# A change to a kernel

A Trainium2 kernel in raw Bass. Each change is traced through the code before it is run; then its result is given, and at the end why.

## The inputs

From the reference program:

~~~python
D_MODEL = 2048
BATCH = 1
SEQ = 256
DEPTH = 2
HEAD_DIM = 64
A_Q_HEADS = D_MODEL // (2 * HEAD_DIM)
A_KV_HEADS = 2
A_WINDOW = 128
B_HEADS = D_MODEL // (2 * HEAD_DIM)
C_HEADS = D_MODEL // HEAD_DIM
C_PAIRS = ((128, 1), (512, 4), (2048, 16))
BLOCK = 128
D_FF = ((8 * D_MODEL // 3 + 255) // 256) * 256
N_EVEN = (DEPTH + 1) // 2
N_ODD = DEPTH // 2
EVEN_IN = (A_Q_HEADS + 2 * A_KV_HEADS + 3 * B_HEADS) * HEAD_DIM
EVEN_OUT = (A_Q_HEADS + B_HEADS) * HEAD_DIM
ODD_IN = 3 * C_HEADS * HEAD_DIM
ODD_OUT = C_HEADS * HEAD_DIM
RMS_EPS = 1e-6
kernel_name = 'hybrid_swa_sink_stickbreak_dilated'
_drawn_inputs = setup_inputs
def setup_inputs(seed: int = 0) -> dict:
    key = jax.random.key(seed)
    ks = jax.random.split(key, 15)
    def normal(k, shape, scale):
        return jax.random.normal(k, shape, jnp.float32) * scale
    out_scale = (2.0 * DEPTH) ** -0.5
    return {
        'x': normal(ks[0], (BATCH, SEQ, D_MODEL), 1.0),
        'attn_norm': 1.0 + normal(ks[1], (DEPTH, D_MODEL), 0.1),
        'ffn_norm': 1.0 + normal(ks[2], (DEPTH, D_MODEL), 0.1),
        'even_w_in': normal(ks[3], (N_EVEN, D_MODEL, EVEN_IN), D_MODEL ** -0.5),
        'even_q_norm': 1.0 + normal(ks[4], (N_EVEN, HEAD_DIM), 0.1),
        'even_k_norm': 1.0 + normal(ks[5], (N_EVEN, HEAD_DIM), 0.1),
        'even_sinks': normal(ks[6], (N_EVEN, A_Q_HEADS), 0.5),
        'even_w_out': normal(ks[7], (N_EVEN, EVEN_OUT, D_MODEL), EVEN_OUT ** -0.5 * out_scale),
        'odd_w_in': normal(ks[8], (N_ODD, D_MODEL, ODD_IN), D_MODEL ** -0.5),
        'odd_q_norm': 1.0 + normal(ks[9], (N_ODD, HEAD_DIM), 0.1),
        'odd_k_norm': 1.0 + normal(ks[10], (N_ODD, HEAD_DIM), 0.1),
        'odd_w_out': normal(ks[11], (N_ODD, ODD_OUT, D_MODEL), ODD_OUT ** -0.5 * out_scale),
        'ffn_w_gate': normal(ks[12], (DEPTH, D_MODEL, D_FF), D_MODEL ** -0.5),
        'ffn_w_up': normal(ks[13], (DEPTH, D_MODEL, D_FF), D_MODEL ** -0.5),
        'ffn_w_down': normal(ks[14], (DEPTH, D_FF, D_MODEL), D_FF ** -0.5 * out_scale),
    }
def setup_inputs(seed=0):
    import zlib
    import numpy as np
    out = dict(_drawn_inputs(seed))
    spreads = {}
    factors = {'even_q_norm': 6.21,
     'even_k_norm': 5.646,
     'even_sinks': 23.683,
     'odd_q_norm': 4.162,
     'odd_k_norm': 4.096}
    for name, (base, spread) in spreads.items():
        noise = np.random.default_rng([zlib.crc32(name.encode()), seed]).standard_normal(out[name].shape)
        drawn = base * np.exp(spread * noise) if base else spread * noise
        out[name] = __import__('jax').numpy.asarray(drawn.astype(out[name].dtype))
    for name, factor in factors.items():
        out[name] = (out[name] * factor).astype(out[name].dtype)
    return out
~~~

## The kernel

This version passes the check below. Parts that the changes do not touch are left out, as marked.

~~~python
from contextlib import ExitStack, contextmanager
import numpy as np
import concourse.bass as bass
from concourse import mybir
F32 = mybir.dt.float32
F32R = mybir.dt.float32r
U16 = mybir.dt.uint16
ALU = mybir.AluOpType
ACT = mybir.ActivationFunctionType
AX_X = mybir.AxisListType.X
P = 128
HD = 64
GROUP = 8
NB = 512
CHUNK = 4 * NB
HALF = CHUNK // 2
RAW = 4
SPLIT = 4
AHEAD = 3
EPS = 1e-6
NEG = -1e30
PLAIN_Q, PLAIN_K = -1, -2
S384 = 3 * P
PAIRS = GROUP // 2
FOUR = (0, 1, 2, 3)
GROUPS_A = ((4, 7, 11, 14, 17, 21, 24, 27, 31, 34, 37), (0, 1, 2, 3, 4, 5, 6, 7), 3, 7)
FIRST_B = ((39, 42, 45, 48, 51, 54), FOUR, 2, 0)
SLOTS24 = ((1, 5, 9, 13, 17, 21), FOUR, 2, 6)
TURN_A = (7, 9, 11, 12, 14, 16, 17, 19)
TURN24 = (5, 7, 9, 11)
class Count:
    def __init__(self):
        self.c, self.per, self.i = 0, 0, None
    def past(self, n):
        return self.i is not None or self.c >= n
    def value(self, more=0, unit=1):
        at = (self.c + more) * unit
        return at if self.i is None else self.i * (self.per * unit) + at
    def slot(self, ring, more=0):
        assert self.per % ring == 0
        return (self.c + more) % ring
    def turn(self, ring, more=0, plus=0, unit=1):
        at = ((self.c + more) // ring + plus) * unit
        return at if self.i is None else self.i * (self.per // ring * unit) + at
class Counts:
    def __init__(self):
        self.half = Count()
        self.chunk = Count()
        self.x = Count()
        self.xT = Count()
        self.rms = Count()
        self.norm = Count()
        self.qkT = Count()
        self.pair = Count()
        self.hT = Count()
        self.kt = Count()
        self.sets = [Count(), Count()]
    @contextmanager
    def loop(self, eng, rounds, sets=(0, 0), **per):
        known = {"half": self.half, "chunk": self.chunk, "norm": self.norm, "qkT": self.qkT, "pair": self.pair,
                 "hT": self.hT, "kt": self.kt}
        every = [(v, per.get(k, 0)) for k, v in known.items()] + list(zip(self.sets, sets))
        start = [v.c for v, _ in every]
        with eng.Fori(0, rounds) as i:
            for v, k in every:
                v.i, v.per = (i, k) if k else (None, 0)
            yield i
            for (v, k), c in zip(every, start):
                assert v.c == c + k, (v.c, c, k)
                v.i, v.c, v.per = None, c + rounds * k, 0
# ... lines 71 to 111 left out
def decoder_kernel(nc, widths, x_in, attn_norm, ffn_norm, even_w_in, even_q_norm, even_k_norm, even_sinks,
                   even_w_out, odd_w_in, odd_q_norm, odd_k_norm, odd_w_out, w_gate, w_up, w_down,
                   consts, bias_in, out):
    _, SEQ, D = x_in.shape
    FF = w_gate.shape[2]
    MT = SEQ // P
    KT = D // P
    JB = D // NB
    FB = FF // NB
    FK = FF // P
    NA = even_sinks.shape[1]
    NC = D // HD
    CG = NC // GROUP
    assert MT == 2 and KT == 16 and JB == 4 and NA == 2 * GROUP and FF % NB == 0
    AQ, AK = NA * HD, 2 * HD
# ... lines 127 to 130 left out
    BIG = ("b_keep", "b_mask", "tri", "ones")
    CONSTS = len(widths) - 1 - len(BIG) + 8 + 1
    HALVES = 4 + 8 * 8 + 2 * 4 * 8 + 3 * CG * 8 + 2 * (2 * FB * 8 + FK * 2)
    BQ = AQ + 2 * AK
    with ExitStack() as ctx:
        def sb(name, shape, dt, stack=ctx):
            return stack.enter_context(nc.sbuf_tensor(name, shape, dt))
        def sem(name):
            return ctx.enter_context(nc.semaphore(name))
# ... lines 140 to 155 left out
        oT_lo = sb("oT_lo", [P, KT, SEQ], F32R)
        q_nat = sb("q_nat", [P, MT, NB], F32)
        k_nat = sb("k_nat", [P, MT, NB], F32)
        v_nat = sb("v_nat", [P, MT, NB], F32)
# ... lines 160 to 174 left out
        msq = sb("msq", [P, MT], F32)
        rstd = sb("rstd", [P, MT], F32)
        hsum = sb("hsum", [P, MT * GROUP], F32)
        hrstd = sb("hrstd", [P, MT * GROUP], F32)
        smax = sb("smax", [P, 2, 2], F32)
        nmax = sb("nmax", [P, 2, 2], F32)
        den = sb("den", [P, 2, 2], F32)
        sink_e = sb("sink_e", [P, 2, 2], F32)
        rden = sb("rden", [P, 2, 2], F32)
        acc = [ctx.enter_context(nc.psum_tensor(f"acc{i}", [P, NB], F32)) for i in range(4)]
        work_all = ctx.enter_context(nc.psum_tensor("work", [P, 4, NB], F32))
        work = [work_all[:, i, :] for i in range(4)]
        down_bank = [work[0:2], acc[0:2], work[2:4], acc[2:4]]
        raw_loaded = [sem(f"raw_loaded{i}") for i in range(RAW)]
        first_loaded = sem("first_loaded")
        const_loaded = sem("const_loaded")
        big_loaded = sem("big_loaded")
        x_loaded = [sem(f"x_loaded{j}") for j in range(JB)]
        gain_loaded = sem("gain_loaded")
        bias_loaded = [sem(f"bias_loaded{i}") for i in range(2)]
        hi_ready = sem("hi_ready")
        lo_ready = sem("lo_ready")
        half_used = sem("half_used")
        acc_free = [sem(f"acc_free{i}") for i in range(2)]
        gainT_done = sem("gainT_done")
        gains_ready = sem("gains_ready")
        x_ready = sem("x_ready")
        xT_done = sem("xT_done")
        xhi_ready = sem("xhi_ready")
        xT_ready = sem("xT_ready")
        sumsq_ready = sem("sumsq_ready")
# ... lines 206 to 241 left out
        result_ready = sem("result_ready")
        stored = sem("stored")
        def xT_banks(j, pair):
            return (work[0:2], work[2:4], acc[0:2])[j % 2 if pair is None else pair]
        def heads_view(t):
            return t.rearrange("p m (h d) -> p (m h) d", d=HD)
        k_dup = k_nat[:, 0, :].rearrange("p (m n) -> p m n", m=MT)
        def score_banks(j, kind):
            b0 = 0 if kind == "soft" else 2 * (j % 2)
            return work_all[:, b0:b0 + 2, 0:S384]
        def out_banks(j, kind):
            b0 = 2 if kind == "soft" else 2 * (j % 2)
            return work_all[:, b0:b0 + 2, S384:NB]
        def both(t):
            return t.unsqueeze(1).broadcast_to([P, 2, S384])
        def taken_out(eng, n):
            for free, taken in zip(acc_free, n.sets):
                if taken.past(1):
                    eng.wait_ge(free, taken.value())
        def walk(eng, e):
            n = Counts()
            e.n = n
            norm_a = e.norm_a
            def half(**what):
                e.half(**what)
                n.half.c += 1
            def evacuate(dst, acc_set):
                e.evacuate(dst, acc_set)
                n.sets[acc_set].c += 1
            def xT(gain, j, needs=None, pair=None):
                e.xT(gain, j, needs, pair)
                n.xT.c += 1
            def norm_b(t):
                e.norm_b(t)
                n.norm.c += 1
            def qkT(src, dst, gain):
                e.qkT(src, dst, gain)
                n.qkT.c += 1
            def attend(slots, k, kind, kt0, layer_c=None, kv=None):
                for what, j, gone in steps_at(slots, k, kind):
                    e.attend(what, j, gone, kind, kt0, layer_c, kv)
                if k == slots[0][-1] + 1:
                    n.pair.c += sum(v is not None for v in slots[1])
            def block(acc_set, src=(xT_hi, xT_lo), extra=None, first=False, added=None):
                x0 = n.xT.c // JB * JB if n.xT.c % JB else n.xT.c - JB
                for k in range(8):
                    half(src=src, kts=(2 * k, 2 * k + 1), acc_set=acc_set, start=k == 0, stop=k == 7,
                         needs=(xT_ready, x0 + k // 2 + 1) if first else None, added=added)
                    if extra:
                        extra(k)
            def residual(banks):
                e.residual(banks)
                n.x.c += 1
            def down_residual(j, behind=0):
                e.down_residual(j, behind)
                n.x.c += 1
            def rms(step):
                if 0 <= step < JB:
                    e.squares(step)
                if step == JB:
                    e.rms()
                    n.rms.c += 1
            def out_projection(gain, kind, layer_c):
# ... lines 305 to 308 left out
                for j in range(JB):
                    for cc in range(last):
                        half(src=src, kts=(2 * cc, 2 * cc + 1), acc_set=j % 2, start=cc == 0, stop=cc == last - 1,
                             needs=(oT_ready, p0 + 2 * cc + 2))
                        if k == 0 and kind == "stick":
                            qkT(q_nat, qT, PLAIN_Q)
                            qkT(k_nat, kT, PLAIN_K)
                        attend(SLOTS24, k, kind, 3 * 4, layer_c)
# ... lines 317 to 327 left out
            def feed_forward(layer):
                x0 = n.x.c
                def with_gate(k):
                    if k == 1:
                        xT(2 + layer, 3, x0)
                    rms(k - 2)
# ... lines 334 to 339 left out
                def hidden(j, k):
                    if k == 1:
                        e.hidden_words()
                    if k == 3:
                        e.hidden_turn()
                    if k == 7:
                        e.hidden(j)
                        n.hT.c += 1
                def ff_block(j, extra=None):
                    block(0, extra=lambda k: hidden(j, k))
                    e.gate(0)
                    n.sets[0].c += 1
                    block(1, extra=extra)
                    e.up(1)
                    n.sets[1].c += 1
                def stage(kt, slot):
                    e.stage(kt, slot)
                    n.kt.c += 1
                with n.loop(eng, FB - 2, half=16, sets=(1, 1), hT=1) as j:
                    ff_block(j)
                ff_block(FB - 2, lambda k: stage(0, 0) if k == 5 else None)
                def rows(at, tiles=4, start=False):
                    for t in range(tiles):
                        half(down=0, stage=t, start=start and t == 0)
                        if start:
                            hidden(FB - 1, 2 * t)
                        stage(at + t + 1, (t + 1) % 4)
                        half(down=1, stage=t, start=start and t == 0)
                        if start:
                            hidden(FB - 1, 2 * t + 1)
                rows(0, start=True)
                with n.loop(eng, FK // 4 - 2, half=8, kt=4) as j:
                    rows(j * 4 + 4)
                rows(FK - 4, tiles=2)
                x0 = n.x.c
                stage(FK - 1, 3)
                half(down=0, stage=2, staged_since=1)
                half(down=0, stage=3, stop=True)
                down_residual(0)
                down_residual(1)
                half(down=1, stage=2)
                if layer == 0:
                    xT(1, 0, x0 + 2, pair=2)
                half(down=1, stage=3, stop=True)
                down_residual(2)
                if layer == 0:
                    xT(1, 1, x0 + 2, pair=0)
                else:
                    down_residual(3)
            e.begin()
            xT(0, 0)
            e.first_split(0)
            xT(0, 1)
            for k in range(1, AHEAD):
                e.first_split(k)
            def with_a_queries(k):
                if k in (1, 3):
                    xT(0, 2 + k // 2)
                rms(k - 3)
            block(1, extra=with_a_queries, first=True)
            evacuate(q_nat, 1)
            for k in range(4):
                half(src=(xT_hi, xT_lo), kts=range(4 * k, 4 * k + 4), acc_set=0, start=k == 0, stop=k == 3,
                     width=2 * P)
                if k == 2:
                    norm_a(q_nat)
            e.evacuate_kv(0)
            n.sets[0].c += 1
            def layer0(t):
                if t == 0:
                    norm_b(q_nat)
                if t == 1:
                    norm_a(k_dup)
                if t == 2:
                    norm_b(k_dup)
                if t == 3:
                    qkT(k_dup, kT, 1)
                    qkT(q_nat, qT, 0)
                attend(GROUPS_A, t, "soft", 0, 0, 0)
                if t == 10:
                    norm_a(q_nat)
                if t == 13:
                    norm_b(q_nat)
                if t == 15:
                    qkT(q_nat, qT, 0)
                if t == 17:
                    evacuate(q_nat, 0)
                if t == 38:
                    qkT(q_nat, qT, PLAIN_Q)
                    qkT(k_nat, kT, PLAIN_K)
                    evacuate(v_nat, 0)
                attend(FIRST_B, t, "stick", 8)
            block(1, extra=layer0)
            evacuate(q_nat, 1)
            block(0, extra=lambda k: layer0(8 + k))
            block(1, extra=lambda k: layer0(16 + k))
            evacuate(k_nat, 1)
            block(0, extra=lambda k: layer0(24 + k))
            block(1, extra=lambda k: layer0(32 + k))
            evacuate(q_nat, 1)
            block(0, extra=lambda k: layer0(40 + k))
            evacuate(k_nat, 0)
            block(1, extra=lambda k: layer0(48 + k))
            evacuate(v_nat, 1)
            out_projection(2, "stick", None)
            feed_forward(0)
            x0 = n.x.c
            def with_queries(k):
                if k == 0:
                    down_residual(3, 1)
                if k == 1:
                    xT(1, 2, x0, pair=1)
                if k == 3:
                    xT(1, 3, x0 + 1, pair=0)
                rms(k - 2)
            block(0, extra=with_queries, first=True)
            evacuate(q_nat, 0)
            block(1, extra=lambda k: norm_a(q_nat) if k == 1 else norm_b(q_nat) if k == 3 else None)
            evacuate(k_nat, 1)
            block(0, extra=lambda k: norm_a(k_nat) if k == 1 else norm_b(k_nat) if k == 3 else None)
            evacuate(v_nat, 0)
            qkT(q_nat, qT, 2)
            qkT(k_nat, kT, 3)
            def group(g, b):
                slope0 = g * GROUP + NA
                def at(t):
                    attend(SLOTS24, t, "soft", g * 4, slope0)
                    if t in (12, 19):
                        norm_a(q_nat if t == 12 else k_nat)
                    if t in (16, 22):
                        norm_b(q_nat if t == 16 else k_nat)
                    if t == 21:
                        qkT(q_nat, qT, 2)
                block(b, extra=at)
                evacuate(q_nat, b)
                block(1 - b, extra=lambda k: at(8 + k))
                evacuate(k_nat, 1 - b)
                block(b, extra=lambda k: at(16 + k))
                evacuate(v_nat, b)
                qkT(k_nat, kT, 3)
            for g in range(CG - 1):
                group(g, (g + 1) % 2)
            out_projection(3, "soft", NA + (CG - 1) * GROUP)
            feed_forward(1)
        def nothing(*args, **named):
            return None
        class Steps:
            def __init__(self, begin=nothing, first_split=nothing, half=nothing, evacuate=nothing,
                         evacuate_kv=nothing, xT=nothing, norm_a=nothing, norm_b=nothing, qkT=nothing,
                         attend=nothing, partial=nothing, residual=nothing, down_residual=nothing,
                         squares=nothing, rms=nothing, gate=nothing, up=nothing, hidden_words=nothing,
                         hidden_turn=nothing, hidden=nothing, stage=nothing):
                self.n, self.begin, self.first_split = None, begin, first_split
                self.half, self.evacuate, self.evacuate_kv, self.xT = half, evacuate, evacuate_kv, xT
                self.norm_a, self.norm_b, self.qkT, self.attend = norm_a, norm_b, qkT, attend
                self.partial, self.residual, self.down_residual = partial, residual, down_residual
                self.squares, self.rms = squares, rms
                self.gate, self.up, self.hidden, self.stage = gate, up, hidden, stage
                self.hidden_words, self.hidden_turn = hidden_words, hidden_turn
        block = ctx.enter_context(nc.Block())
        @block.sync
        def _(sp):
            n = Counts()
            def chunk(src, tiles=None):
                if n.chunk.past(RAW):
                    sp.wait_ge(lo_ready, n.chunk.value(1 - RAW, unit=2))
                s = n.chunk.slot(RAW)
                dst = raw[:, s, :]
                if tiles:
                    dst = dst.rearrange("p (t n) -> p t n", t=tiles)
                sp.dma_start(dst, src).then_inc(raw_loaded[s], 16)
                n.chunk.c += 1
            def columns(w, cols, which=range(KT // 4), turn=()):
                wv = w.rearrange("(c t p) n -> c p t n", t=4, p=P)
                for k in which:
                    chunk(wv[k][:, :, cols], 4)
                    if k in turn:
                        turn_weights()
            turned = Count()
            def turn_weights():
                turned.c += 1
                b = (turned.c - 1) % 2
                sp.wait_ge(p_split, turned.c)
                if turned.c > 2:
                    sp.wait_ge(pt_merged, 2 * (turned.c - 2))
                sp.dma_start_transpose(p_wordsT[:, b, :, :, :].rearrange("p w h (k q) -> p (w h k) q", q=P),
                                       p_words[:, b, :, :, :].rearrange("p w h k -> p (w h k)")
                                       ).then_inc(p_turned[b], 16)
                if turned.c + 2 <= bias_in.shape[0]:
                    load_bias(turned.c + 1)
            def load_bias(s):
                if s >= 2:
                    sp.wait_ge(max_made, s - 1)
                sp.dma_start(bias[:, s % 2, :, :], bias_in[s]).then_inc(bias_loaded[s % 2], 16)
            def within(turns, first):
                return [t - first for t in turns if first <= t < first + 4]
            def out_projection(w, turns=()):
                for which in (range(3), [3]):
                    for j in range(JB):
                        first = 3 * j if len(which) == 3 else 12 + j
                        columns(w, slice(j * NB, (j + 1) * NB), which,
                                [k for i, k in enumerate(which) if first + i in turns])
            def feed_forward(layer):
                with n.loop(sp, FB, chunk=8) as j:
                    columns(w_gate[layer], bass.ds(j * NB, NB))
                    columns(w_up[layer], bass.ds(j * NB, NB))
                with n.loop(sp, FK // 4 - 1, chunk=4) as j:
                    for t in range(4):
                        chunk(w_down[layer][bass.ds(j * (4 * P) + t * P, P), :])
                for t in (FK - 4, FK - 3):
                    chunk(w_down[layer][t * P:(t + 1) * P, :])
                rest = w_down[layer][(FK - 2) * P:, :].rearrange("(t p) n -> p t n", p=P)
                for b in range(2):
                    chunk(rest[:, :, b * HALF:(b + 1) * HALF], 2)
            def load_x(j):
                sp.dma_start(x[:, :, j * NB:(j + 1) * NB],
                             x_in[0].rearrange("(m p) n -> p m n", p=P)[:, :, j * NB:(j + 1) * NB]
                             ).then_inc(x_loaded[j], 16)
            sp.dma_start(ident[:, :], consts[:, OFF["ident"]:OFF["ident"] + P]).then_inc(gain_loaded, 16)
            load_x(0)
            first = even_w_in[0].rearrange("(c t p) n -> c p t n", t=2, p=P)
            for h, loaded in enumerate((first_loaded, raw_loaded[0])):
                sp.dma_start(raw[:, 0, h * HALF:(h + 1) * HALF].rearrange("p (t n) -> p t n", t=2),
                             first[h][:, :, 0:NB]).then_inc(loaded, 16)
                if h == 0:
                    load_x(1)
            n.chunk.c += 1
            for k in range(1, KT // 4):
                columns(even_w_in[0], slice(0, NB), [k])
                if k < 3:
                    load_x(k + 1)
            kv = even_w_in[0].rearrange("(c t p) n -> c p t n", t=8, p=P)
            for k in range(2):
                chunk(kv[k][:, :, AQ:AQ + 2 * AK], 8)
            load_bias(0)
            load_bias(1)
            for name in BIG:
                sp.dma_start(c[name][:, :], consts[:, OFF[name]:OFF[name] + widths[name]]).then_inc(big_loaded, 16)
            for i, first in enumerate([NB] + [BQ + t * AQ + g * NB for g in range(2) for t in range(3)]):
                columns(even_w_in[0], slice(first, first + NB), turn=within(TURN_A, 4 * i))
            out_projection(even_w_out[0])
            feed_forward(0)
            for g in range(CG):
                turns = [t for t in TURN24 if t < 12 and g >= 1] + [t - 12 for t in TURN24 if t >= 12 and g >= 2]
                for t in range(3):
                    columns(odd_w_in[0], slice(g * NB + t * D, (g + 1) * NB + t * D), turn=within(turns, 4 * t))
            out_projection(odd_w_out[0], [t - 12 for t in TURN24 if t >= 12] + list(TURN24))
            feed_forward(1)
            for j in range(JB):
                for m in range(MT):
                    sp.wait_ge(result_ready, j * MT + m + 1)
                    sp.dma_start(out[0, m * P:(m + 1) * P, j * NB:(j + 1) * NB],
                                 x[:, m, j * NB:(j + 1) * NB]).then_inc(stored, 16)
            sp.wait_ge(stored, 16 * JB * MT)
        @block.gpsimd
        def _(pool):
            def begin():
                for name in widths:
                    if name not in BIG and name != "ident":
                        pool.dma_start(c[name][:, :],
                                       consts[:, OFF[name]:OFF[name] + widths[name]]).then_inc(const_loaded, 16)
                for col, g in enumerate((even_q_norm, even_k_norm, odd_q_norm, odd_k_norm)):
                    for r in range(2):
                        pool.dma_start(qk_gain[r * HD:(r + 1) * HD, col:col + 1],
                                       g.rearrange("a d -> d a")).then_inc(const_loaded, 16)
                pool.dma_start(sinks[:, :], even_sinks[0:1, :].broadcast_to([P, NA])).then_inc(const_loaded, 16)
                pool.wait_ge(const_loaded, 16 * CONSTS)
            def rms():
                pool.wait_ge(msq_ready, e.n.rms.value(1))
                pool.tensor_tensor(rstd[:, :], msq[:, :], c["half"][:, 0:MT], ALU.pow).then_inc(rstd_ready, 1)
            def norm_b(t):
                pool.wait_ge(hsum_ready, e.n.norm.value(1))
                w = GROUP if t is k_dup else MT * GROUP
                pool.tensor_tensor(hrstd[:, 0:w], hsum[:, 0:w], c["half"][:, 0:w], ALU.pow).then_inc(hrstd_ready, 1)
            e = Steps(begin=begin, rms=rms, norm_b=norm_b)
            walk(pool, e)
        @block.scalar
        def _(act):
            def split(more):
                n = e.n
                if n.half.i is None and n.half.c + more >= HALVES:
                    return
                s, r = n.half.slot(SPLIT, more), n.half.slot(2 * RAW, more)
                if n.half.i is None and n.half.c + more == 0:
                    act.wait_ge(first_loaded, 16)
                else:
                    act.wait_ge(raw_loaded[r // 2], n.half.turn(2 * RAW, more, plus=1, unit=16))
                if n.half.i is not None or n.half.c + more >= SPLIT:
                    act.wait_ge(half_used, n.half.value(more + 1 - SPLIT))
                act.activation(w_hi[:, s, :], raw[:, r // 2, (r % 2) * HALF:(r % 2 + 1) * HALF],
                               ACT.Copy).then_inc(hi_ready, 1)
            def begin():
                for r, g in ((0, attn_norm), (2 * KT, ffn_norm)):
                    act.dma_start(s_buf[r:r + 2 * KT, 0, 0:P],
                                  g.rearrange("l (t p) -> (l t) p", p=P)).then_inc(gain_loaded, 16)
                act.preload_act_table_set("natural_log_exp_and_others")
                act.wait_ge(gainT_done, 1)
                act.activation(gains[:, :], work[3][:, 0:4 * KT], ACT.Copy).then_inc(gains_ready, 1)
                act.wait_ge(gains_ready, 1)
            def evacuate(dst, acc_set):
                n = e.n
                act.wait_ge(half_used, n.half.value())
                act.wait_ge(rstd_ready, n.rms.value())
                if dst is v_nat:
                    act.wait_ge(o_done, n.pair.value())
                elif n.qkT.past(1):
                    act.wait_ge(qkT_done, n.qkT.value())
                for m in range(MT):
                    last = act.activation(dst[:, m, :], acc[2 * acc_set + m][:, :], ACT.Copy, scale=rstd[:, m:m + 1])
                last.then_inc(acc_free[acc_set], 1)
            def evacuate_kv(acc_set):
                act.wait_ge(half_used, e.n.half.value())
                act.wait_ge(rstd_ready, 1)
                for m in range(MT):
                    for g in range(2):
                        for r in range(2):
                            act.activation(k_dup[:, m, (2 * g + r) * HD:(2 * g + r + 1) * HD],
                                           acc[2 * acc_set + m][:, g * HD:(g + 1) * HD], ACT.Copy,
                                           scale=rstd[:, m:m + 1])
                    last = act.activation(v_nat[:, m, 0:AK], acc[2 * acc_set + m][:, AK:2 * AK], ACT.Copy,
                                          scale=rstd[:, m:m + 1])
                last.then_inc(acc_free[acc_set], 1)
            def xT_high(gain, j, needs, pair):
                act.wait_ge(xT_done, e.n.xT.value(1))
                for t in range(4):
                    kt = 4 * j + t
                    last = act.activation(xT_hi[:, kt, :],
                                          xT_banks(j, pair)[t // 2][:, (t % 2) * SEQ:(t % 2 + 1) * SEQ],
                                          ACT.Copy, scale=gains[:, gain * KT + kt:gain * KT + kt + 1])
                last.then_inc(xhi_ready, 1)
            def squares(j):
                n = e.n
                if n.rms.c == 0:
                    act.wait_ge(x_loaded[j], 16)
                else:
                    act.wait_ge(x_ready, n.x.c - JB + j + 1)
# ... lines 676 to 681 left out
                last.then_inc(sumsq_ready, 1)
            def qkT(src, dst, gain):
                act.wait_ge(qkT_done, e.n.qkT.value(1))
                if e.n.qkT.c == 0 and e.n.qkT.i is None:
                    act.wait_ge(qgain_made, 1)
                banks = work[2:4] if dst is kT else work[0:2]
                if src is k_dup:
                    banks = banks[0:1]
                scale = {PLAIN_Q: HD ** -0.5, PLAIN_K: 1.0}[gain] if gain < 0 else qk_gain[:, gain:gain + 1]
                for b, bank in enumerate(banks):
                    last = act.activation(dst[:, 2 * b:2 * b + 2, :].rearrange("p a b -> p (a b)"), bank[:, :],
                                          ACT.Copy, scale=scale)
                last.then_inc(qkT_ready, 1)
            def attend(what, j, gone, kind, kt0, slope, kv):
                n = e.n
                pair = n.pair.value(j + 1)
# ... lines 698 to 736 left out
            def gate(acc_set):
                n = e.n
                act.wait_ge(half_used, n.half.value())
                act.wait_ge(rstd_ready, n.rms.value())
                if n.sets[1].past(1):
                    act.wait_ge(acc_free[1], n.sets[1].value())
                for m in range(MT):
                    last = act.activation(silu_g[:, m, :], acc[2 * acc_set + m][:, :], ACT.Silu,
                                          scale=rstd[:, m:m + 1])
                last.then_inc(acc_free[acc_set], 1)
            def hidden_turn():
                n = e.n
                act.wait_ge(words_ready, n.hT.value(1))
                act.nop(nofuse=True)
                for w in range(2):
                    for m in range(MT):
                        act.dma_start_transpose(wordsT[:, w, :, m * P:(m + 1) * P],
                                                words[:, w, m, :]).then_inc(wordsT_loaded, 16)
            def stage(kt, t):
                n = e.n
                act.wait_ge(hT_ready, n.hT.value())
                if n.kt.past(4):
                    act.wait_ge(half_used, n.half.value(-4))
                act.activation(stage_hi[:, t, :], hT[:, bass.ds(kt, 1), :].rearrange("p a b -> p (a b)"),
                               ACT.Copy).then_inc(shi_ready, 1)
            e = Steps(begin=begin, first_split=split, half=lambda **w: split(AHEAD), evacuate=evacuate,
                      evacuate_kv=evacuate_kv, xT=xT_high, squares=squares, qkT=qkT, attend=attend,
                      gate=gate, hidden_turn=hidden_turn, stage=stage)
            walk(act, e)
        @block.vector
        def _(dve):
            def split(more):
                n = e.n
                if n.half.i is None and n.half.c + more >= HALVES:
                    return
                s, r = n.half.slot(SPLIT, more), n.half.slot(2 * RAW, more)
                dve.wait_ge(hi_ready, n.half.value(more + 1))
                dve.tensor_tensor(w_lo[:, s, :], raw[:, r // 2, (r % 2) * HALF:(r % 2 + 1) * HALF],
                                  w_hi[:, s, :].bitcast(F32), ALU.subtract).then_inc(lo_ready, 1)
            def first_split(k):
                if k < AHEAD - 1:
                    split(k)
            def evacuate_kv(acc_set):
                dve.wait_ge(const_loaded, 16 * CONSTS)
                for col in (0, 2):
                    last = dve.tensor_scalar(qk_gain[:, col:col + 1], qk_gain[:, col:col + 1], HD ** -0.5, None,
                                             ALU.mult)
                last.then_inc(qgain_made, 1)
            def xT_low(gain, j, needs, pair):
                dve.wait_ge(xhi_ready, e.n.xT.value(1))
                for t in range(4):
                    kt = 4 * j + t
                    last = dve.scalar_tensor_tensor(
                        out=xT_lo[:, kt, :], in0=xT_banks(j, pair)[t // 2][:, (t % 2) * SEQ:(t % 2 + 1) * SEQ],
                        scalar=gains[:, gain * KT + kt:gain * KT + kt + 1], in1=xT_hi[:, kt, :].bitcast(F32),
                        op0=ALU.mult, op1=ALU.subtract)
                last.then_inc(xT_ready, 1)
            def rms():
                k = e.n.rms.value(1)
                dve.wait_ge(sumsq_ready, k * JB)
                dve.tensor_reduce(msq[:, :], sumsq[:, :, :], AX_X, ALU.add).then_inc(sum_made, 1)
                dve.wait_ge(sum_made, k)
                dve.tensor_scalar(msq[:, :], msq[:, :], 1.0 / D, EPS, ALU.mult, ALU.add).then_inc(msq_ready, 1)
            def norm_a(t):
                k = e.n.norm.value(1)
                v = heads_view(t)
                w = v.shape[1]
                sqv = sq[:, :, :].rearrange("p m n -> p (m n)")[:, 0:w * HD].rearrange("p (h d) -> p h d", d=HD)
                taken_out(dve, e.n)
                dve.tensor_tensor(sqv, v, v, ALU.mult).then_inc(sq_made, 1)
                dve.wait_ge(sq_made, k)
                dve.tensor_reduce(hsum[:, 0:w], sqv, AX_X, ALU.add).then_inc(hsum_made, 1)
                dve.wait_ge(hsum_made, k)
                dve.tensor_scalar(hsum[:, 0:w], hsum[:, 0:w], 1.0 / HD, EPS, ALU.mult, ALU.add).then_inc(hsum_ready, 1)
            def norm_b(t):
                v = heads_view(t)
                w = v.shape[1]
                dve.wait_ge(hrstd_ready, e.n.norm.value(1))
                dve.tensor_tensor(v, v, hrstd[:, 0:w].unsqueeze(2).broadcast_to([P, w, HD]),
                                  ALU.mult).then_inc(normed, 1)
            def attend(what, j, gone, kind, kt0, slope, kv):
                n = e.n
                pair = n.pair.value(j + 1)
# ... lines 820 to 884 left out
            def partial(banks, j):
                n = e.n
                dve.wait_ge(half_used, n.half.value())
                dve.wait_ge(sumsq_ready, n.rms.value(unit=JB))
                for m in range(MT):
                    xs = x[:, m, j * NB:(j + 1) * NB]
                    last = dve.tensor_tensor(xs, banks[m][:, :], xs, ALU.add)
                last.then_inc(acc_free[j % 2], 1)
            def residual(banks):
                n = e.n
                j = n.x.c % JB
                dve.wait_ge(half_used, n.half.value())
                for s in range(2):
                    dve.wait_ge(acc_free[s], n.sets[s].value())
                for m in range(MT):
                    xs = x[:, m, j * NB:(j + 1) * NB]
                    last = dve.tensor_tensor(xs, banks[m][:, :], xs, ALU.add)
                last.then_inc(x_ready, 1)
# ... lines 903 to 919 left out
            def up(acc_set):
                n = e.n
                dve.wait_ge(half_used, n.half.value())
                dve.wait_ge(acc_free[0], n.sets[0].value())
                if n.hT.past(1):
                    dve.wait_ge(words_ready, n.hT.value())
                for m in range(MT):
                    last = dve.scalar_tensor_tensor(out=hid[:, m, :], in0=acc[2 * acc_set + m][:, :],
                                                    scalar=rstd[:, m:m + 1], in1=silu_g[:, m, :],
                                                    op0=ALU.mult, op1=ALU.mult)
                last.then_inc(acc_free[acc_set], 1)
            def hidden_words():
                n = e.n
                dve.wait_ge(acc_free[1], n.sets[1].value())
                if n.hT.past(1):
                    dve.wait_ge(wordsT_loaded, n.hT.value(unit=4 * 16))
                pairs = hid[:, :, :].rearrange("p m n -> p (m n)").bitcast(U16).rearrange("p (n w) -> p n w", w=2)
                for w in range(2):
                    last = dve.tensor_copy(words[:, w, :, :].rearrange("p m n -> p (m n)"), pairs[:, :, w])
                last.then_inc(words_ready, 1)
            def hidden(j):
                n = e.n
                dve.wait_ge(wordsT_loaded, n.hT.value(1, unit=4 * 16))
                pairs = hT[:, bass.ds(j * 4, 4), :].rearrange("p a q -> p (a q)").bitcast(U16)
                for w in range(2):
                    last = dve.tensor_copy(pairs.rearrange("p (n w) -> p n w", w=2)[:, :, w],
                                           wordsT[:, w, :, :].rearrange("p a q -> p (a q)"))
                last.then_inc(hT_ready, 1)
            def stage(kt, t):
                dve.wait_ge(shi_ready, e.n.kt.value(1))
                dve.tensor_tensor(stage_lo[:, t, :], hT[:, bass.ds(kt, 1), :].rearrange("p a b -> p (a b)"),
                                  stage_hi[:, t, :].bitcast(F32), ALU.subtract).then_inc(slo_ready, 1)
            e = Steps(first_split=first_split, half=lambda **w: split(AHEAD - 1), evacuate_kv=evacuate_kv, xT=xT_low,
                      rms=rms, norm_a=norm_a, norm_b=norm_b, attend=attend, partial=partial,
                      residual=residual, down_residual=down_residual, up=up, hidden_words=hidden_words,
                      hidden=hidden, stage=stage)
            walk(dve, e)
        @block.tensor
        def _(pe):
            scored = Count()
            def begin():
                pe.wait_ge(gain_loaded, 16 * 3)
                pe.transpose(work[3][:, 0:4 * KT], s_buf[0:4 * KT, 0, 0:P],
                             ident[0:4 * KT, 0:4 * KT]).then_inc(gainT_done, 1)
            def three(out_ps, x_hi, x_lo, wh, wl, start, stop):
                pe.matmul(out_ps, x_hi, wh, start=start, stop=False)
                pe.matmul(out_ps, x_hi, wl, start=False, stop=False)
                return pe.matmul(out_ps, x_lo, wh, start=False, stop=stop)
            def half(src=None, kts=None, acc_set=None, start=False, stop=False, width=NB, needs=None,
                     added=None, down=None, stage=None, staged_since=0):
                n = e.n
                s = n.half.slot(SPLIT)
                pe.wait_ge(lo_ready, n.half.value(1))
                if down is None:
                    if start and n.sets[acc_set].past(1):
                        pe.wait_ge(acc_free[acc_set], n.sets[acc_set].value())
                    if start and added is not None:
# ... lines 977 to 979 left out
                    for a, kt in enumerate(kts):
                        wh, wl = (w[:, s, a * width:(a + 1) * width] for w in (w_hi, w_lo))
                        for m in range(MT):
                            rows = slice(m * P, (m + 1) * P)
                            last = three(acc[2 * acc_set + m][:, 0:width], src[0][:, kt, rows], src[1][:, kt, rows],
                                         wh, wl, start and a == 0, stop and a == len(kts) - 1)
                else:
# ... lines 987 to 999 left out
            def four_by_two(src, banks, tiles=4):
                for t in range(tiles):
                    for m in range(MT):
                        at = (t % 2) * SEQ + m * P
                        last = pe.transpose(banks[t // 2][:, at:at + P], src(m, t), ident[:, :])
                return last
            def xT(gain, j, needs, pair):
                n = e.n
                if needs is None:
                    pe.wait_ge(x_loaded[j], 16)
                else:
                    pe.wait_ge(x_ready, needs)
                if n.xT.c >= 2:
                    pe.wait_ge(xT_ready, n.xT.c - 1)
                if n.xT.c == 1:
                    pe.wait_ge(gains_ready, 1)
                four_by_two(lambda m, t: x[:, m, (4 * j + t) * P:(4 * j + t + 1) * P],
                            xT_banks(j, pair)).then_inc(xT_done, 1)
            def qkT(src, dst, gain):
                n = e.n
                if gain < 0:
# ... lines 1021 to 1025 left out
                if dst is qT and scored.c:
                    pe.wait_ge(max_made, scored.c)
                banks = work[2:4] if dst is kT else work[0:2]
                four_by_two(lambda m, t: src[:, m, t * P:(t + 1) * P], banks,
                            2 if src is k_dup else 4).then_inc(qkT_done, 1)
            def attend(what, j, gone, kind, kt0, slope, kv):
                n = e.n
                pair = n.pair.value(j + 1)
                rows = [slice(b * HD, (b + 1) * HD) for b in range(2)]
                if what == "pv":
# ... lines 1036 to 1041 left out
                    pt, o = t_buf if kind == "soft" else p_buf, out_banks(j, kind)
                    for k, m, first, stop in ((0, 1, True, False), (0, 0, True, True), (1, 1, False, True)):
                        for b in range(2):
                            h = 2 * (j % 4) + b if kv is None else j // 4
# ... lines 1046 to 1048 left out
                if (what, kind) == ("mid", "stick"):
# ... lines 1050 to 1052 left out
                    for b in range(2):
                        pe.matmul(banks[:, b, :], c["tri"][:, :], t_buf[:, b, :], start=False, stop=False,
                                  skip_group_check=True)
                        last = pe.matmul(banks[:, b, P:SEQ], c["ones"][:, :], t_buf[:, b, SEQ:S384], start=False,
                                         stop=True, skip_group_check=True)
                    last.then_inc(mid_done, 1)
                if what == "qk" and j % PAIRS == 0:
                    pe.wait_ge(qkT_ready, n.qkT.value())
                    taken_out(pe, n)
                if (what, kind) == ("qk", "soft"):
# ... lines 1063 to 1066 left out
                    key = j if kv is None else j // 4
                    for m, (lo, hi) in ((1, (P, S384)), (0, (0, P))):
                        for b in range(2):
                            last = pe.matmul(work[b][:, lo:hi], qT[rows[b], j % 4, m * P:(m + 1) * P],
                                             kT[rows[b], key, 0:hi - lo], start=True, stop=True)
                    last.then_inc(s_done, 1)
                if (what, kind) == ("qk", "stick"):
                    banks = score_banks(j, kind)
                    for b in range(2):
                        pe.matmul(banks[:, b, 0:SEQ], kT[rows[b], j, 0:P], qT[rows[b], j, :], start=True, stop=False,
                                  skip_group_check=True)
                    for b in range(2):
                        last = pe.matmul(banks[:, b, SEQ:S384], kT[rows[b], j, P:SEQ], qT[rows[b], j, P:SEQ],
                                         start=False, stop=False, skip_group_check=True)
                    last.then_inc(s_done, 1)
            e = Steps(begin=begin, half=half, xT=xT, qkT=qkT, attend=attend)
            walk(pe, e)
_INS = ['x', 'attn_norm', 'ffn_norm', 'even_w_in', 'even_q_norm', 'even_k_norm', 'even_sinks', 'even_w_out',
        'odd_w_in', 'odd_q_norm', 'odd_k_norm', 'odd_w_out', 'ffn_w_gate', 'ffn_w_up', 'ffn_w_down']
def kernel(**inputs):
    import numpy as _np
    import concourse.bacc as _bacc
    from concourse import mybir as _mybir
    from concourse.bass_utils import run_bass_kernel_spmd as _run
    nc = _bacc.Bacc("TRN2", target_bir_lowering=False, num_devices=1)
    consts, widths, bias = make_constants(inputs['even_sinks'].shape[1], inputs['x'].shape[2] // HD)
    arrays, args = {}, []
    for name, a in [(name, inputs[name]) for name in _INS] + [('consts', consts), ('bias', bias)]:
        a = _np.ascontiguousarray(a)
        arrays[f"in_{name}_dram"] = a
        args.append(nc.dram_tensor(f"in_{name}_dram", a.shape, _mybir.dt.from_np(a.dtype), kind="ExternalInput").ap())
    args.append(nc.dram_tensor("out_0_dram", inputs['x'].shape, _mybir.dt.float32, kind="ExternalOutput").ap())
# ... lines 1099 to 1102 left out
~~~

## The check

Each version is built for the chip and then run in the instruction-level simulator with its race detector on. The run must end, and the outputs must be finite and agree with the reference within bounds. A version can fail by a data race, a semaphore race, a deadlock, NaN or inf, wrong values, a read of memory that it has not written, or a refusal by the build. The simulator fills memory that was never written with NaN and refuses most reads of bytes that still belong to an earlier tile.

## Change 1, to the kernel above

~~~diff
--- before.py
+++ after.py
@@ -187,6 +187,7 @@
         down_bank = [work[0:2], acc[0:2], work[2:4], acc[2:4]]
         raw_loaded = [sem(f"raw_loaded{i}") for i in range(RAW)]
         first_loaded = sem("first_loaded")
+        zeros_made = sem("zeros_made")
         const_loaded = sem("const_loaded")
         big_loaded = sem("big_loaded")
         x_loaded = [sem(f"x_loaded{j}") for j in range(JB)]
@@ -254,6 +255,10 @@
             return work_all[:, b0:b0 + 2, S384:NB]
         def both(t):
             return t.unsqueeze(1).broadcast_to([P, 2, S384])
+        def load_x(eng, j):
+            eng.dma_start(x[:, :, j * NB:(j + 1) * NB],
+                          x_in[0].rearrange("(m p) n -> p m n", p=P)[:, :, j * NB:(j + 1) * NB]
+                          ).then_inc(x_loaded[j], 16)
         def taken_out(eng, n):
             for free, taken in zip(acc_free, n.sets):
                 if taken.past(1):
@@ -389,9 +394,11 @@
             e.begin()
             xT(0, 0)
             e.first_split(0)
+            e.first_split(1)
+            e.keep_busy(8)
             xT(0, 1)
-            for k in range(1, AHEAD):
-                e.first_split(k)
+            e.keep_busy(1)
+            e.first_split(2)
             def with_a_queries(k):
                 if k in (1, 3):
                     xT(0, 2 + k // 2)
@@ -484,12 +491,12 @@
         def nothing(*args, **named):
             return None
         class Steps:
-            def __init__(self, begin=nothing, first_split=nothing, half=nothing, evacuate=nothing,
+            def __init__(self, begin=nothing, keep_busy=nothing, first_split=nothing, half=nothing, evacuate=nothing,
                          evacuate_kv=nothing, xT=nothing, norm_a=nothing, norm_b=nothing, qkT=nothing,
                          attend=nothing, partial=nothing, residual=nothing, down_residual=nothing,
                          squares=nothing, rms=nothing, gate=nothing, up=nothing, hidden_words=nothing,
                          hidden_turn=nothing, hidden=nothing, stage=nothing):
-                self.n, self.begin, self.first_split = None, begin, first_split
+                self.n, self.begin, self.keep_busy, self.first_split = None, begin, keep_busy, first_split
                 self.half, self.evacuate, self.evacuate_kv, self.xT = half, evacuate, evacuate_kv, xT
                 self.norm_a, self.norm_b, self.qkT, self.attend = norm_a, norm_b, qkT, attend
                 self.partial, self.residual, self.down_residual = partial, residual, down_residual
@@ -551,23 +558,17 @@
                 rest = w_down[layer][(FK - 2) * P:, :].rearrange("(t p) n -> p t n", p=P)
                 for b in range(2):
                     chunk(rest[:, :, b * HALF:(b + 1) * HALF], 2)
-            def load_x(j):
-                sp.dma_start(x[:, :, j * NB:(j + 1) * NB],
-                             x_in[0].rearrange("(m p) n -> p m n", p=P)[:, :, j * NB:(j + 1) * NB]
-                             ).then_inc(x_loaded[j], 16)
             sp.dma_start(ident[:, :], consts[:, OFF["ident"]:OFF["ident"] + P]).then_inc(gain_loaded, 16)
-            load_x(0)
             first = even_w_in[0].rearrange("(c t p) n -> c p t n", t=2, p=P)
             for h, loaded in enumerate((first_loaded, raw_loaded[0])):
                 sp.dma_start(raw[:, 0, h * HALF:(h + 1) * HALF].rearrange("p (t n) -> p t n", t=2),
                              first[h][:, :, 0:NB]).then_inc(loaded, 16)
-                if h == 0:
-                    load_x(1)
             n.chunk.c += 1
+            load_x(sp, 1)
             for k in range(1, KT // 4):
                 columns(even_w_in[0], slice(0, NB), [k])
                 if k < 3:
-                    load_x(k + 1)
+                    load_x(sp, k + 1)
             kv = even_w_in[0].rearrange("(c t p) n -> c p t n", t=8, p=P)
             for k in range(2):
                 chunk(kv[k][:, :, AQ:AQ + 2 * AK], 8)
@@ -629,6 +630,7 @@
                 act.activation(w_hi[:, s, :], raw[:, r // 2, (r % 2) * HALF:(r % 2 + 1) * HALF],
                                ACT.Copy).then_inc(hi_ready, 1)
             def begin():
+                load_x(act, 0)
                 for r, g in ((0, attn_norm), (2 * KT, ffn_norm)):
                     act.dma_start(s_buf[r:r + 2 * KT, 0, 0:P],
                                   g.rearrange("l (t p) -> (l t) p", p=P)).then_inc(gain_loaded, 16)
@@ -773,6 +775,8 @@
                 dve.wait_ge(hi_ready, n.half.value(more + 1))
                 dve.tensor_tensor(w_lo[:, s, :], raw[:, r // 2, (r % 2) * HALF:(r % 2 + 1) * HALF],
                                   w_hi[:, s, :].bitcast(F32), ALU.subtract).then_inc(lo_ready, 1)
+            def begin():
+                dve.memset(q_nat[:, 0, 0:2 * P], 0.0).then_inc(zeros_made, 1)
             def first_split(k):
                 if k < AHEAD - 1:
                     split(k)
@@ -949,7 +953,7 @@
                 dve.wait_ge(shi_ready, e.n.kt.value(1))
                 dve.tensor_tensor(stage_lo[:, t, :], hT[:, bass.ds(kt, 1), :].rearrange("p a b -> p (a b)"),
                                   stage_hi[:, t, :].bitcast(F32), ALU.subtract).then_inc(slo_ready, 1)
-            e = Steps(first_split=first_split, half=lambda **w: split(AHEAD - 1), evacuate_kv=evacuate_kv, xT=xT_low,
+            e = Steps(begin=begin, first_split=first_split, half=lambda **w: split(AHEAD - 1), evacuate_kv=evacuate_kv, xT=xT_low,
                       rms=rms, norm_a=norm_a, norm_b=norm_b, attend=attend, partial=partial,
                       residual=residual, down_residual=down_residual, up=up, hidden_words=hidden_words,
                       hidden=hidden, stage=stage)
@@ -957,7 +961,12 @@
         @block.tensor
         def _(pe):
             scored = Count()
+            def keep_busy(times):
+                for _ in range(times):
+                    pe.matmul(acc[0][:, 0:P], q_nat[:, 0, 0:P], q_nat[:, 0, P:2 * P], start=True, stop=True)
             def begin():
+                pe.wait_ge(zeros_made, 1)
+                keep_busy(11)
                 pe.wait_ge(gain_loaded, 16 * 3)
                 pe.transpose(work[3][:, 0:4 * KT], s_buf[0:4 * KT, 0, 0:P],
                              ident[0:4 * KT, 0:4 * KT]).then_inc(gainT_done, 1)
@@ -1079,7 +1088,7 @@
                         last = pe.matmul(banks[:, b, SEQ:S384], kT[rows[b], j, P:SEQ], qT[rows[b], j, P:SEQ],
                                          start=False, stop=False, skip_group_check=True)
                     last.then_inc(s_done, 1)
-            e = Steps(begin=begin, half=half, xT=xT, qkT=qkT, attend=attend)
+            e = Steps(begin=begin, keep_busy=keep_busy, half=half, xT=xT, qkT=qkT, attend=attend)
             walk(pe, e)
 _INS = ['x', 'attn_norm', 'ffn_norm', 'even_w_in', 'even_q_norm', 'even_k_norm', 'even_sinks', 'even_w_out',
         'odd_w_in', 'odd_q_norm', 'odd_k_norm', 'odd_w_out', 'ffn_w_gate', 'ffn_w_up', 'ffn_w_down']
~~~

### Trace

1. The hunks, in the diff's order.
 - A new semaphore `zeros_made`.
 - A shared helper `load_x(eng, j)`, which writes `x[:, :, j*NB:(j+1)*NB]` and increments `x_loaded[j]`.
 - `walk`: `first_split(1)` moves ahead of `xT(0, 1)`; `keep_busy(8)` comes before it and `keep_busy(1)` after it; `first_split(2)` stays after.
 - `Steps`: a new keyword `keep_busy`, default `nothing`.
 - sync: the local `load_x` goes, block 0 is no longer loaded there, and block 1 is loaded after both halves of raw slot 0.
 - scalar `begin`: `load_x(act, 0)` comes first.
 - vector `begin`: memset of `q_nat[:, 0, 0:256]`.
 - tensor: `keep_busy` writes `acc[0][:, 0:128]` from `q_nat`; `begin` waits and runs it 11 times.

2. `zeros_made` has one increment, `dve.memset(q_nat[:, 0, 0:2 * P], 0.0).then_inc(zeros_made, 1)`, and one wait, `pe.wait_ge(zeros_made, 1)`. The value goes 0 to 1 once, so no other increment can meet the wait. The memset is the first Vector instruction and waits for nothing, so PE passes.

3. Does each block of `x` still arrive exactly once? Block 0 comes from the scalar queue and block 1 from sync after the two slot-0 loads. In the loop over k = 1, 2, 3, `if k < 3: load_x(sp, k + 1)` gives blocks 2 and 3. Each `x_loaded[j]` therefore reaches 16 from one DMA. The waits are `pe.wait_ge(x_loaded[j], 16)` in `xT` and `act.wait_ge(x_loaded[j], 16)` in `squares`. The scalar queue now starts the load of block 0, and `squares` on that queue still waits for the full 16, so issue order is not relied upon. The Trainium skill's DMA page says that only the full 16 means that all data has landed, which both waits ask for.

4. Do the DMA counts on other semaphores change? `gain_loaded` takes `ident` from sync and two gain loads from scalar, 3 × 16 = 48, matching `pe.wait_ge(gain_loaded, 16 * 3)`. The new scalar DMA increments `x_loaded[0]`, not `gain_loaded`. `first_loaded` and `raw_loaded[0]` get 16 each as before, with `n.chunk.c` at 1 afterwards. Counts agree.

5. The helper's scope: it sits beside `taken_out` in the kernel body, after `x_loaded` is defined, and takes the engine as an argument. `x` is read by name in several engine bodies; its allocation is on left-out lines. The removed local had the same expression with `sp` in place of `eng`. No stale one-argument call remains among the sync lines: the calls are `load_x(sp, 1)` and `load_x(sp, k + 1)`.

6. Can the reordered splits deadlock? On scalar the order is `xT_high(0,0)`, split(0), split(1), `xT_high(0,1)`, split(2).
 - split(0): slot 0, r = 0, waits `first_loaded` 16.
 - split(1): slot 1, r = 1, waits `raw_loaded[0]` at turn (1 // 8 + 1) × 16 = 16.
 - split(2): slot 2, r = 2, waits `raw_loaded[1]` 16.
 None reaches the `half_used` wait, since `more` stays below `SPLIT` = 4. Sync issues chunks 0 to 3 without a `lo_ready` wait, because `past(RAW)` needs a count of 4. No loop of waits forms there.

7. On Vector, `first_split` acts for k < 2, so split(0) and split(1) wait `hi_ready` 1 and 2 and now both precede `xT_low(0,1)`. Scalar makes both values before its `xT_high(0,1)`, so the two orders match. split(2) on Vector runs at the first `half`, waiting `hi_ready` 3, which scalar makes right after `xT_high(0,1)`. PE's first half waits `lo_ready` 1, long since made. `hi_ready` and `lo_ready` still rise in index order 1, 2, 3. The suspicion of a cycle closes with PE's `xT(0,1)`: it waits `x_loaded[1]` and `gains_ready`, neither of which depends on a split.

8. Are the new matmul operands legal and written? `q_nat` is `[P, 2, 512]` F32 in SBUF. The stationary operand is columns 0 to 127 and the moving operand 128 to 255, all 128 partitions from 0. The memset covers 0 to 255 of m = 0, exactly the union. The output is 128 fp32 columns, 512 bytes inside one bank of 2 KiB. Both operands have one dtype, plain F32, and F32 `x` and `ident` already pass through PE in `xT`. Each product is 0 × 0, finite.

9. Does `keep_busy` collide on a PSUM bank? It writes `acc[0]`. `begin` transposes into `work[3]`; `xT(0,0)` uses `work[0:2]`; `xT(0,1)` uses `work[2:4]`; the first block has `acc_set=1`, that is `acc[2]` and `acc[3]`. The first printed user of `acc[0]` is the key/value product with `acc_set=0`, also on PE, with `start` at its first matmul. The skill's PSUM page says matmuls start and complete in program order and that such a start clears the bits and overwrites, so the zeros leave no trace. Its reader, `evacuate_kv`, waits `half_used`.

10. Could `squares`, partly left out, touch `acc[0]`? Its output is unseen. It first runs at k = 3 of the first block, after scalar's `xT_high(0,2)` at k = 1, which waits `xT_done` 3. PE makes that after all 11 + 8 + 1 = 20 busy matmuls. It is ordered whatever its destination.

11. Can the later rewrite of `q_nat` overtake the busy reads? `evacuate(q_nat, 1)` on scalar begins with `act.wait_ge(half_used, n.half.value())`, value 8. The halves follow every busy matmul on PE, although the lines that increment `half_used` are left out of `half`. The memset precedes PE's reads through `zeros_made`, so the chain memset, matmuls, halves, evacuation also orders the two writes. Vector's next access, `norm_a(q_nat)`, calls `taken_out`, which waits `acc_free[1]` from that evacuation.

12. Are the PE groups well formed? Each busy matmul opens and closes its own group with `start=True, stop=True`, so no group stays open in `acc[0]`. The repeated writes are by one engine in order.

13. Do other engines reach a missing step? `Steps` assigns `self.keep_busy`; gpsimd, scalar and vector take `nothing`. Vector passes `begin=begin`, whose body uses no counter. `keep_busy` is defined in the tensor body before `begin` calls it and changes no `Counts`, so the walks stay in step. SBUF gains nothing.

14. Weighing: no fault was found. The riskiest new access is the borrowing of `q_nat` and `acc[0]`; the former closes with the `half_used` wait in `evacuate`, the latter with PE order and `start`. The remaining doubt is in the left-out allocation and `half` lines. The forecast is a pass.

Verdict before the run: it passes the check (chance of passing: 93 in 100).

### Result

The version passed the check. It also gave the right result on a Trainium2 chip.

## Why change 1 passed

A near version failed with a data race:

~~~text
PsumBankConflict: PSUM bank conflict (core 0): Activation READ(work) and the earlier PE WRITE(work) both use PSUM bank 6, partitions 0-31, and nothing orders them: the earlier instruction is PE instruction #37 and engine Activation is only synchronized with PE instructions through #36.
Prior Instruction I-4996 :  PE Matmult out=[dt.float32@work_set+1024:[[2048, 128], [1, 128]]] in=[dt.float32@q_nat_set+128:[[1024, 128], [1, 128]], dt.float32@q_nat_set:[[1024, 128], [1, 128]]] start_tensor_calc=True stop_tensor_calc=True tile_size=(128, 128) tile_position=(0, 0) 
[cut]
~~~

From that version to this one:

~~~diff
--- before.py
+++ after.py
@@ -964,5 +964,5 @@
             def keep_busy(times):
                 for _ in range(times):
-                    pe.matmul(work[2][:, 0:P], q_nat[:, 0, 0:P], q_nat[:, 0, P:2 * P], start=True, stop=True)
+                    pe.matmul(acc[0][:, 0:P], q_nat[:, 0, 0:P], q_nat[:, 0, P:2 * P], start=True, stop=True)
             def begin():
                 pe.wait_ge(zeros_made, 1)
~~~

The easiest place to break is the bank that `keep_busy` writes. In `walk`, `xT(0, 1)` is followed at once by `e.keep_busy(1)`, and PE has no wait between them. `xT_banks(1, None)` gives `work[2:4]`, which scalar reads in `xT_high` after `act.wait_ge(xT_done, ...)`.

Counting PE's matmuls and transposes: 11 busy and 1 transpose in `begin`, 8 in `xT(0, 0)`, 8 busy, 8 in `xT(0, 1)`. The last transpose is #36 and carries `xT_done`; the trailing busy matmul is #37.

The near version's message names exactly that: a write from `q_nat` to work, bank 6, as #37, with Activation synchronized only through #36. The reader is likely `xT_high(0, 1)`; the message does not name its instruction. The zeros could also replace transposed data not yet read.

In this version the line is `pe.matmul(acc[0][:, 0:P], ...)`. No printed access of another engine touches `acc[0]` before `evacuate_kv`, which waits `half_used`. The key/value product on PE overwrites the zeros first, through `start=k == 0`.

The rule, from the skill's PSUM page and the message, is that two engines' accesses to one bank and quadrant must be ordered.

The trace in hindsight. The forecast was right. Step 9 decided it: it listed `work[2:4]` for `xT(0,1)` and found `acc[0]` apart from it, with PE order and `start` covering the later use. It did not say that the busy matmul after `xT(0,1)`, had it written `work[2]`, would race with scalar's read of that bank, which the near version shows. Step 11 rested partly on the left-out `half_used` increments in `half`, step 5 on the left-out allocation of `x`; the pass leaves no failure in either. Step 10 did not need the unseen output of `squares`, since its ordering argument covers any destination.

To carry over. When filler matmuls are added between real PE work, check that their PSUM bank is not one another engine still reads after the semaphore of the preceding PE instruction, since a filler placed after that increment is not covered by a wait for it.
